# A change to a kernel

A Trainium2 kernel in Tile. Each change is traced through the code before it is run; then its result is given, and at the end why.

## The inputs

From the reference program:

~~~python
D_MODEL = 1024
BATCH = 1
SEQ = 1024
DEPTH = 1
GRID_W = 64
CTX_LEN = 256
S5_WIDTH = 512
S5_GROUP_CH = 16
S5_GROUPS = S5_WIDTH // S5_GROUP_CH
S5_STATE = 64
DT_MIN = 1e-3
DT_MAX = 1e-1
CONV_WIDTH = 512
CONV_K = 3
N_EXPERT_GROUPS = 4
EXPERTS_PER_GROUP = 8
N_EXPERTS = N_EXPERT_GROUPS * EXPERTS_PER_GROUP
EXPERT_FF = 512
TOP_K_IN_GROUP = 2
EXPERT_BLOCK = 128
IN_PROJ_WIDTH = S5_WIDTH + 3 * CONV_WIDTH + 2 * D_MODEL
ALPHA = (2.0 * DEPTH) ** 0.25
BETA = (8.0 * DEPTH) ** -0.25
LN_EPS = 1e-6
POS_BASE = 10000.0
kernel_name = 'hybrid_s5_shortconv_hmoe_prefix_block'
~~~

The reference program's inputs, by name, type and shape:

~~~text
x: float32 [1, 1024, 1024]
c: float32 [1, 1024]
ctx: float32 [1, 256, 1024]
c_ctx: float32 [1024]
w_ada: float32 [1, 1024, 6144]
b_ada: float32 [1, 6144]
w_in: float32 [1, 1024, 4096]
s5_log_dt_f: float32 [1, 32]
s5_a_re_f: float32 [1, 32, 64]
s5_a_im_f: float32 [1, 32, 64]
s5_b_re_f: float32 [1, 32, 64, 16]
s5_b_im_f: float32 [1, 32, 64, 16]
s5_c_re_f: float32 [1, 32, 16, 64]
s5_c_im_f: float32 [1, 32, 16, 64]
s5_log_dt_b: float32 [1, 32]
s5_a_re_b: float32 [1, 32, 64]
s5_a_im_b: float32 [1, 32, 64]
s5_b_re_b: float32 [1, 32, 64, 16]
s5_b_im_b: float32 [1, 32, 64, 16]
s5_c_re_b: float32 [1, 32, 16, 64]
s5_c_im_b: float32 [1, 32, 16, 64]
s5_d: float32 [1, 32, 16]
s5_w_glu_val: float32 [1, 512, 1024]
s5_w_glu_gate: float32 [1, 512, 1024]
conv_w: float32 [1, 3, 512]
conv_w_out: float32 [1, 512, 1024]
w_o: float32 [1, 1024, 1024]
ln1_g: float32 [1, 1024]
ln1_b: float32 [1, 1024]
router_w_group: float32 [1, 1024, 4]
router_b_group: float32 [1, 4]
router_w_expert: float32 [1, 1024, 32]
router_b_expert: float32 [1, 32]
exp_w_gate: float32 [1, 32, 1024, 512]
exp_w_up: float32 [1, 32, 1024, 512]
exp_w_down: float32 [1, 32, 512, 1024]
ln2_g: float32 [1, 1024]
ln2_b: float32 [1, 1024]
~~~

## The kernel

This version passes the check below. Parts that the changes do not touch are left out, as marked.

~~~python
import math
from itertools import count
from contextlib import ExitStack
import concourse.bass as bass
import concourse.tile as tile
from concourse import mybir
from concourse.masks import make_identity
from concourse._compat import with_exitstack
F32 = mybir.dt.float32
F32R = mybir.dt.float32r
BF16 = mybir.dt.bfloat16
I32 = mybir.dt.int32
AF = mybir.ActivationFunctionType
ALU = mybir.AluOpType
AX = mybir.AxisListType
PSUM = bass.MemoryType.PSUM
DRAM = bass.MemoryType.DRAM
P = 128
T = 1024
D = 1024
NT = T // P
NK = D // P
NE = 32
FF = 512
NPAIR = 16
CH = 8
NJ = T // CH
NJC = 32
ALPHA = 2.0 ** 0.25
EPS = 1e-6
SLOTS = 128
NB = 8
BIG = 128.0
HUGE = 1e30
MAGIC = 12582912.0
# ... lines 36 to 43 left out
def block_kernel(ctx: ExitStack, tc: tile.TileContext, I, out):
    nc = tc.nc
    V, S, G, PE = nc.vector, nc.scalar, nc.gpsimd, nc.tensor
    def pool(stack, name, bufs=1, **kw):
        return stack.enter_context(tc.tile_pool(name=name, bufs=bufs, reuse_waits="tile", **kw))
# ... lines 49 to 51 left out
    def dram(name, shape, dtype=F32):
        return scratch.tile(shape, dtype, tag=name, name=name)
    def sb(pl, name, shape, dtype=F32, **kw):
        return pl.tile(shape, dtype, tag=kw.pop("tag", name), name=name, **kw)
# ... lines 56 to 76 left out
    def split(hi, lo, src, eng=None):
        S.activation(hi, src, AF.Copy)
        (eng or V).tensor_tensor(lo, src, hi.bitcast(F32), op=ALU.subtract)
    def mm3(ps, a, b, first, last):
        PE.matmul(ps, a[0], b[0], start=first, stop=False)
        PE.matmul(ps, a[0], b[1], start=False, stop=False)
        PE.matmul(ps, a[1], b[0], start=False, stop=last)
    def ln_stats(pl, src):
        st = sb(pl, "st", [P, 2, 6])
        V.bn_stats(st[:, 0, :], src[:, 0:512])
        V.bn_stats(st[:, 1, :], src[:, 512:1024])
        mv = sb(pl, "mv", [P, 2])
        V.bn_aggr(mv, st)
        ve = sb(pl, "ve", [P, 1])
        V.tensor_scalar(ve, mv[:, 1:2], EPS, None, op0=ALU.add)
        rs = sb(pl, "rs", [P, 1])
        G.tensor_tensor(rs, ve, neghalf, op=ALU.pow)
        return mv[:, 0:1], rs
    mid = ExitStack()
    uj = sb(pool(mid, "uj"), "uj", [P, 32, CH, 16])
# ... lines 97 to 115 left out
    def prep_small(sp):
        sh = [P, 2, NPAIR]
        def t(name):
            return sb(sp, name, sh, bufs=1)
        sa = sb(sp, "sa", [P, 6, NPAIR], bufs=1)
        S.dma_start(sa, I["s5_a"])
# ... lines 122 to 126 left out
        def exp_to(o, x):
            V.tensor_scalar(x, x, 88.0, -87.0, op0=ALU.min, op1=ALU.max)
            yield
            V.tensor_scalar(kk, x, LOG2E, MAGIC, op0=ALU.mult, op1=ALU.add)
# ... lines 131 to 154 left out
        V.tensor_scalar(kk, th, INV2PI, MAGIC, op0=ALU.mult, op1=ALU.add)
        yield
        V.tensor_scalar(kk, kk, MAGIC, None, op0=ALU.subtract)
# ... lines 158 to 161 left out
        V.tensor_scalar(th, th, 0.5, None, op0=ALU.mult)
# ... lines 163 to 169 left out
        for n in range(5, 0, -1):
            sg = -1.0 if n % 2 else 1.0
            V.scalar_tensor_tensor(sn, sn, sg / math.factorial(2 * n + 1), t2, op0=ALU.add, op1=ALU.mult)
            yield
            V.scalar_tensor_tensor(cs, cs, sg / math.factorial(2 * n), t2, op0=ALU.add, op1=ALU.mult)
            yield
        V.scalar_tensor_tensor(t1, sn, 1.0, th, op0=ALU.add, op1=ALU.mult)
        yield
        V.tensor_scalar(cs, cs, 1.0, None, op0=ALU.add)
        yield
        V.scalar_tensor_tensor(sn, t1, 2.0, cs, op0=ALU.mult, op1=ALU.mult)
# ... lines 181 to 237 left out
        def bro(ap):
            return ap.unsqueeze(3).to_broadcast([P, 2, NPAIR, 16])
        bre, bim = sbm[:, 0:2], sbm[:, 2:4]
        for r, (x, y), op in ((0, (bre, bim), ALU.subtract), (1, (bim, bre), ALU.add)):
# ... lines 242 to 252 left out
    RW = {}
    def fetch(key, src, shape):
        RW[key] = sb(rawp, "raw", shape)
        ld(RW[key], src)
    PIECES = [x + 8 * y for x in range(8) for y in range(2)]
    XT = {}
    def load_x(key, src):
        XT[key] = sb(lp, "xt", [P, D], bufs=3)
        ld(XT[key], src)
# ... lines 262 to 267 left out
    def on_pe(n, w):
        for k in range(NK):
            PE.matmul(mt_ps[:, n, :], w[:, k, :], sc[:, k, :], start=(k == 0), stop=(k == NK - 1))
    def on_dve(n, w):
        acc = sb(lp, "acc", [P, 2, P])
        for k in range(NK):
            for v in range(2):
                if k == 0:
                    V.tensor_scalar(acc[:, v], w[:, 0, :], sc[:, 0, v:v + 1], None, op0=ALU.mult)
                else:
                    V.scalar_tensor_tensor(acc[:, v], w[:, k, :], sc[:, k, v:v + 1], acc[:, v], op0=ALU.mult, op1=ALU.add)
                yield
        for v in range(2):
            PE.matmul(mt_ps[:, n, v:v + 1], acc[:, v], ones, start=True, stop=True)
    small = prep_small(lp)
    for x, n in enumerate(PIECES):
        w = RW.pop(n)
        if x % 2 == 0:
            on_pe(n, w)
        else:
            for _ in on_dve(n, w):
                next(small, None)
        if x + 4 < len(PIECES):
            n = PIECES[x + 4]
            fetch(n, I["w_ada"][n], [P, NK, P])
        else:
            i = x + 4 - len(PIECES)
            fetch(("u", i), I["w_u"][i], [P, 2, 512])
# ... lines 296 to 298 left out
    for _ in small:
        pass
    bTb = bT.unsqueeze(2).to_broadcast([P, 16, 2])
    V.scalar_tensor_tensor(modT[:, 0:8], mt_ps[:, 0:8], 0.0, bTb[:, 0:8], op0=ALU.add, op1=ALU.add)
    V.scalar_tensor_tensor(modT[:, 8:16], mt_ps[:, 8:16], 1.0, bTb[:, 8:16], op0=ALU.add, op1=ALU.add)
    CO = T - 2 * P
    XN = {}
    def ln_a(key):
        xt = XT.pop(key)
        if type(key) is int:
            pp = sb(ps1, "pp", [P, 512])
            PE.matmul(pp, sel[:, key, :], cemb, start=True, stop=True)
            G.tensor_tensor(xt[:, 0:512], xt[:, 0:512], posr, op=ALU.add)
            V.tensor_add(xt[:, 512:1024], xt[:, 512:1024], pp)
            ld(xs_d[key], xt)
        mu, rs = ln_stats(lp, xt)
        XN[key] = sb(lp, "xn", [P, D])
        V.tensor_scalar(XN[key], xt, mu, rs, op0=ALU.subtract, op1=ALU.mult)
    def ln_b(key):
        xn = XN.pop(key)
        which, off = (0, key * P) if type(key) is int else (1, CO + key[1] * P)
        for q in range(2):
            pt = sb(ps1, "tp", [P, 4, P], bufs=3)
# ... lines 322 to 330 left out
            V.tensor_copy(a, tm)
            (G if q else V).tensor_tensor(b, tm, a.bitcast(F32), op=ALU.subtract)
    wuh = sb(wup, "wuh", [P, NK, 512], F32R)
    wul = sb(wup, "wul", [P, NK, 512], F32R)
    def split_u(i):
        split(wuh[:, 2 * i:2 * i + 2], wul[:, 2 * i:2 * i + 2], RW.pop(("u", i)), G)
    def gemm_x(i):
        pu = sb(ps1, "pu", [P, 512], bufs=2)
        for k in range(NK):
            mm3(pu, (hh[:, k, i * P:(i + 1) * P], hl[:, k, i * P:(i + 1) * P]), (wuh[:, k, :], wul[:, k, :]), k == 0, k == NK - 1)
        S.activation(uj[:, :, i, :], pu.rearrange("p (g c) -> p g c", c=16), AF.Copy)
    UT, UC = {}, {}
    def ctx_gemm(m):
        pu = sb(ps1, "pu", [P, 512], bufs=2)
        for k in range(NK):
            mm3(pu[:, 0:256], (wuh[:, k, m * P:(m + 1) * P], wul[:, k, m * P:(m + 1) * P]),
                (hh[:, k, CO:T], hl[:, k, CO:T]), k == 0, k == NK - 1)
        UT[m] = sb(lp, "ut", [P, 256])
        S.activation(UT[m], pu[:, 0:256], AF.Copy)
    def ctx_t1(m):
        UC[m] = sb(wup, "ucj", [NJC, 8, CH, 16], bufs=2)
        for q in range(2):
            pt = sb(ps1, "tp", [P, 4, P], bufs=3)
            for z in range(4):
                s_ = 4 * q + z
                PE.transpose(pt[0:NJC, z, :], UT[m][:, s_ * NJC:(s_ + 1) * NJC], ident)
            V.tensor_copy(UC[m][:, :, 4 * q:4 * q + 4, :].rearrange("p g s c -> p s g c"),
                          pt[0:NJC].rearrange("p s (g c) -> p s g c", c=16))
    def ctx_t2(m):
        pt = sb(ps1, "tp", [P, 512], bufs=3)
        for z in range(8):
            PE.transpose(pt[:, z * NJC:(z + 1) * NJC], UC[m][:, z].rearrange("p s c -> p (s c)"), ident[0:NJC, 0:NJC])
        split(uch[:, 8 * m:8 * m + 8], ucl[:, 8 * m:8 * m + 8], pt[:, 0:256].rearrange("p (a b) -> p a b", a=8))
    seq_x = [0, 1, ("c", 0), ("c", 1), 2, 3, 4, 5, 6, 7]
    src_x = [I["x"][k] if type(k) is int else I["ctx"][k[1]] for k in seq_x]
    load_x(seq_x[2], src_x[2])
    for i in range(4):
# ... lines 368 to 394 left out
    def ada_rest(q, pl, ps, tag, **kw):
# ... lines 396 to 401 left out
        pb = sb(ps, tag, [P, 512], **kw)
        PE.matmul(pb[0:1, 0:P], ones, acc, start=True, stop=True)
        br, mr = sb(pl, "br", [1, P]), sb(pl, "mr", [1, P])
        ld(br, I["b_ada"][0:1, 2048 + q * P:2048 + (q + 1) * P])
        V.tensor_add(mr, pb[0:1, 0:P], br)
        ld(mod_d[q // 8:q // 8 + 1, (q % 8) * P:(q % 8 + 1) * P], mr)
    def gemm_unit(u):
        w = sb(rawq, "raw", [P, NK, P])
        ld(w, I["w_r"][u])
        wh, wl = sb(wq, "wh", [P, NK, P], F32R), sb(wq, "wl", [P, NK, P], F32R)
        split(wh, wl, w, G)
        pg = [sb(ps2, f"g{n}", [P, 512], bufs=2) for n in range(2)]
        for n in range(2):
            for k in range(NK):
                mm3(pg[n], (wh[:, k, :], wl[:, k, :]), (hh[:, k, n * 512:(n + 1) * 512], hl[:, k, n * 512:(n + 1) * 512]),
                    k == 0, k == NK - 1)
        return pg
    def merge_unit(u):
        pg = gemm_unit(12 + u)
        for n in range(2):
            sg = sb(sgp, "sg", [P, 512])
            S.activation(sg, pg[n], AF.Sigmoid)
            S.dma_start(sig_d[u, :, n * 512:(n + 1) * 512], sg)
# ... lines 425 to 434 left out
    QN = 4
    full = [P, QN, CH, 16]
    def cmul(eng, n, q, tab, d, lo, a, b, c_, d_, op_re, op_im):
        sl = slice(QN * q, QN * q + QN)
        def pw(r):
            return tab[:, d, r, sl, lo:lo + CH].unsqueeze(3).to_broadcast(full)
        def mt(ap):
            return ap[:, sl].unsqueeze(2).to_broadcast(full)
        re, im, x, y = (sb(sp, f"c{n}{z}", full) for z in "rixy")
        eng.tensor_tensor(re, pw(0), mt(a), op=ALU.mult)
# ... lines 445 to 448 left out
        eng.tensor_tensor(im, im, y, op=op_im)
        return re, im
    def store(dst, hi, lo):
        for n, s_ in enumerate((hi, lo)):
            ld(dst(n), s_.bitcast(F32))
    def prep_v(q, d):
        tab, lo = (pd, 1) if d == 0 else (pa, 0)
        br, bi = bb[:, 0, d], bb[:, 1, d]
        vv = cmul(V, 0, q, tab, d, lo, br, bi, bi, br, ALU.subtract, ALU.add)
        for r in range(2):
            pt = sb(ps2, "t", [P, 4, P], bufs=4)
            for z in range(4):
                PE.transpose(pt[:, z, :], vv[r][:, z].rearrange("p a b -> p (a b)"), ident)
            svh, svl = sb(sp, "svh", [P, 8, 64], F32R, bufs=2), sb(sp, "svl", [P, 8, 64], F32R, bufs=2)
            split(svh, svl, pt.rearrange("p z (g n) -> p (z g) n", g=2))
            dr = (2 * d + r) * 64
            store(lambda n: w_d[n, 8 * q:8 * q + 8, :, dr:dr + 64].rearrange("g s n -> s g n"), svh, svl)
    def prep_r(q):
# ... lines 467 to 476 left out
        for z in range(QN):
            for n, (d, r) in enumerate(((0, 0), (0, 1), (1, 0), (1, 1))):
                PE.matmul(k0[:, z, :], bps[d][:, r, z, :], (scm[:, d] if r == 0 else ncim[:, d])[:, QN * q + z, :],
                          start=(n == 0), stop=(n == 3))
        dd = sb(sp, "dd", [32, QN, 16])
# ... lines 482 to 484 left out
        for d in range(2):
            tab, lo = (pa, 1) if d == 0 else (pd, 0)
            cr, ci, ni = scm[:, d], scm[:, 2 + d], ncim[:, d]
            rr = cmul(G if d else V, d, q, tab, d, lo, cr, ci, ni, cr, ALU.subtract, ALU.subtract)
            pk = sb(ps2, "t", [P, 4, P], bufs=4)
            for z in range(4):
                for r in range(2):
                    PE.matmul(pk[0:32, z, :], bps[d][:, r, z, :],
                              rr[r][:, z].rearrange("p a b -> p (a b)"), start=(r == 0), stop=(r == 1))
            dst = kk[:, :, 9:17, :] if d == 0 else kk[:, :, 0:8, :]
            S.activation(dst, pk[0:32].rearrange("p a (t c) -> p a t c", t=CH), AF.Copy)
            for r in range(2):
                rh, rl = (sb(sp, f"r{x}", [P, QN, P], F32R, bufs=2) for x in "hl")
                split(rh, rl, rr[r].rearrange("p q a b -> p q (a b)"), G if r else V)
                store(lambda n: r_d[n, sl, :, 2 * d + r, :].rearrange("q p t -> p q t"), rh, rl)
        kh, kl = (sb(sp, f"k{x}", [32, QN, 272], F32R) for x in "hl")
        split(kh, kl, kk.rearrange("p q t c -> p q (t c)"))
        store(lambda n: k_d[n, sl].rearrange("q p x -> p q x"), kh, kl)
    def prep_m():
        for s in range(CH):
            for n in range(2):
                ld(w_d[n, :, s * 16:(s + 1) * 16, 256:384],
                   k_d[n].rearrange("q (h c) x -> (q h) c x", h=2)[:, :, (8 - s) * 16:(16 - s) * 16])
# ... lines 508 to 521 left out
    def s5_in(pr):
# ... lines 523 to 534 left out
        for h in range(2):
            g = 2 * pr + h
            pv = sb(ps2, "t", [P, 512], bufs=4)
            mm3(pv[:, 0:384], (uh[:, h, :], ul[:, h, :]), (wh[:, h, :], wl[:, h, :]), True, True)
            S.activation(vj[:, :, h, :], pv[:, 0:256].rearrange("p (a b) -> p a b", a=4), AF.Copy)
            V.tensor_copy(uj[:, g].rearrange("p s c -> p (s c)"), pv[:, 256:384])
            pc = sb(ps2, "t", [P, 512], bufs=4)
            mm3(pc[0:NJC, 0:256], (uch[:, g, :], ucl[:, g, :]), (wh[:, h, 0:256], wl[:, h, 0:256]), True, True)
            V.tensor_copy(vjc[:, :, h, :], pc[0:NJC, 0:256].rearrange("p (a b) -> p a b", a=4))
        pv = sb(ps2, "t", [P, 4, P], bufs=4)
# ... lines 545 to 548 left out
        for d in range(2):
            for src, dst, n in ((pv, vs, NJ), (pc, vc, NJC)):
                s_ = src[:, 2 * d:2 * d + 2, :]
                o_ = dst[:, 1:n + 1, :].rearrange("p j (d r q) -> p d r q j", d=2, r=2)[:, d, :, pr, :]
                if n == NJ:
                    S.activation(o_, s_ if d == 0 else s_[:, :, ::-1], AF.Copy)
                else:
                    V.tensor_copy(o_, s_ if d == 0 else s_[:, :, ::-1])
    def scan_step(buf, i):
        cur = buf[:, i, :].rearrange("p (d r q) -> p d r q", d=2, r=2)
        new = buf[:, i + 1, :].rearrange("p (d r q) -> p d r q", d=2, r=2)
        a = sb(s5w, "sa1", [P, 2, 2, NPAIR], bufs=2)
        b = sb(s5w, "sa2", [P, 2, 2, NPAIR], bufs=2)
        V.tensor_tensor(a, cur, ca, op=ALU.mult)
        V.tensor_tensor(b, cur[:, :, ::-1, :], cb, op=ALU.mult)
        V.tensor_tensor(new, new, a, op=ALU.add)
        V.tensor_tensor(new, new, b, op=ALU.add)
    def conv_unit(m):
# ... lines 567 to 577 left out
        L = T - P
        V.scalar_tensor_tensor(ac[:, P:T], v[:, 0:L], w0, ac[:, P:T], op0=ALU.mult, op1=ALU.add)
        V.scalar_tensor_tensor(ac[:, 0:L], v[:, P:T], w2, ac[:, 0:L], op0=ALU.mult, op1=ALU.add)
        def edge(t_, t0):
            return t_[:, t0 * P:(t0 + 1) * P].rearrange("p (r j) -> p r j", j=8)
        a0, a7, v0, v7 = edge(ac, 0), edge(ac, 7), edge(v, 0), edge(v, 7)
        V.scalar_tensor_tensor(a0[:, :, 1:8], v7[:, :, 0:7], w0, a0[:, :, 1:8], op0=ALU.mult, op1=ALU.add)
# ... lines 585 to 630 left out
        py = sb(ps2, "t", [P, 512], bufs=4)[:, 0:256]
# ... lines 632 to 670 left out
    vals = sb(late, "vals", [P, NT, 2, 6], BF16)
    iota = sb(late, "iota", [P, 2 * P])
    bigp = pool(ctx, "big", NT)
    MG = [sb(bigp, "raw", [P, 2, NK, P], F32R) for _ in range(NT)]
    ph4 = ExitStack()
    vp = pool(ph4, "va", side="right")
    gw = pool(ph4, "gw", 2, side="right")
    gt = pool(ph4, "gt", 2, side="right")
    ps4 = pool(ph4, "ps4", space=PSUM)
    vh, vl = sb(vp, "vh", [P, 4, T], F32R), sb(vp, "vl", [P, 4, T], F32R)
    for m in range(4):
        vb = sb(gt, "vb", [P, T], bufs=1)
        ld(vb, vb_d[m])
        split(vh[:, m], vl[:, m], vb, G)
    for m in range(NK):
        ws = []
        for x, nm in enumerate(("w_val", "w_gate", "w_cout")):
            w = sb(gw, "gr", [P, 4, P], bufs=3)
            ld(w, I[nm][m])
            a, b = sb(gw, f"wh{x}", [P, 4, P], F32R), sb(gw, f"wl{x}", [P, 4, P], F32R)
            split(a, b, w, G)
            ws.append((a, b))
        for n in range(2):
            c = slice(n * 512, (n + 1) * 512)
            sga, sgb = sb(gt, "sga", [P, 512]), sb(gt, "sgb", [P, 512])
            ld(sga, sig_d[m, :, c])
            ld(sgb, sig_d[8 + m, :, c])
            po, pv, pg = (sb(ps4, t_, [P, 512], bufs=2) for t_ in ("po", "pv", "pg"))
            for ps_, (a, b), (rh, rl) in ((po, ws[2], (vh, vl)), (pg, ws[1], (yh, yl)), (pv, ws[0], (yh, yl))):
                for k in range(4):
                    mm3(ps_, (a[:, k, :], b[:, k, :]), (rh[:, k, c], rl[:, k, c]), k == 0, k == 3)
            sgm = sb(gt, "sgm", [P, 512])
            S.activation(sgm, pg, AF.Sigmoid)
            G.tensor_tensor(sgm, sgm, sga, op=ALU.mult)
            V.tensor_mul(sgb, po, sgb)
            V.tensor_mul(sga, pv, sgm)
            V.tensor_add(sga, sga, sgb)
            for z in range(4):
                split(MG[4 * n + z][:, 0, m, :], MG[4 * n + z][:, 1, m, :], sga[:, z * P:(z + 1) * P])
        ada_rest(16 + 2 * m, gt, ps4, "ab")
        ada_rest(17 + 2 * m, gt, ps4, "ab")
    OW = {}
    def fetch_o(i):
        OW[i] = sb(owp, "ow", [P, D])
        ld(OW[i], I["w_o"][i])
    for i in range(2):
        fetch_o(i)
    ld(g2, mod_d[0].partition_broadcast(P))
    ph4.close()
    yo.close()
    BATCHES = ((0, 4), (4, 2), (6, 1), (7, 1))
    POOL_LO = ((1, 1), (3, 1), (4, 1), (5, 1))
    ph5 = ExitStack()
    op = pool(ph5, "wo", side="right")
    o2 = pool(ph5, "o2", 2, side="right")
    q1 = pool(ph5, "rq", side="right")
    ps5 = pool(ph5, "ps5", space=PSUM)
    lg = sb(q1, "lg", [P, NT, 36])
    NX = 3
    gpool = pool(ctx, "gran")
    xgs = [sb(gpool, "xg0", [P, D])]
    G.memset(xgs[0], 0.0)
    hip, lop = pool(ctx, "hi", NK), pool(ctx, "lo", NK)
    def granule(dtype=F32R, x=0):
        a, b = (hip, lop) if x < NK else (hi2, lo2)
        return sb(a, "hi", [P, D], dtype), sb(b, "lo", [P, D], dtype)
    WO = [granule() for _ in range(NK)]
    for i in range(NK):
        w = OW.pop(i)
        (V if i % 2 else G).tensor_tensor(w, w, g2, op=ALU.mult)
        split(*WO[i], w)
        if i + 2 < NK:
            fetch_o(i + 2)
    bc = {}
    for n, nm in ((1, "sh2"), (2, "sc2")):
        bc[nm] = sb(op, nm, [P, D])
        ld(bc[nm], mod_d[n].partition_broadcast(P))
    V.tensor_scalar(bc["sc2"], bc["sc2"], 1.0, None, op0=ALU.add)
    ld(g2, mod_d[3].partition_broadcast(P))
    l1g, l1b = sb(op, "l1g", [P, D]), sb(op, "l1b", [P, D])
    ld(l1g, I["ln1_g"].partition_broadcast(P))
    ld(l1b, I["ln1_b"].partition_broadcast(P))
    rw = sb(op, "rw", [P, NK, 36])
    ld(rw, I["w_rt"])
    rb = sb(op, "rb", [P, 36])
    ld(rb, I["b_rt"].partition_broadcast(P))
    ii = sb(q1, "ii", [P, 2 * P], I32)
    G.iota(ii, [[1, 2 * P]], base=0, channel_multiplier=0)
    V.tensor_copy(iota, ii)
    i128 = sb(q1, "i128", [P, 8])
    V.tensor_scalar(i128, iota[:, 0:8], -BIG, None, op0=ALU.add)
    io8 = iota[:, 0:8]
    pid = sb(q1, "pid", [P, 1], I32)
    G.iota(pid, [[0, 1]], base=0, channel_multiplier=1)
    pidf = sb(q1, "pidf", [P, 1])
    V.tensor_copy(pidf, pid)
    lt = sb(q1, "lt", [P, P], BF16)
    V.tensor_scalar(lt, iota[:, 0:P], pidf, None, op0=ALU.is_gt)
    onb = sb(q1, "onb", [P, P], BF16)
    V.memset(onb, 1.0)
    mb = sb(q1, "mb", [P, NT, NE], BF16)
    V.tensor_scalar(vals[:, :, :, 0].rearrange("p a b -> p (a b)"), pidf.to_broadcast([P, 2 * NT]), 1.0, None, op0=ALU.add)
    V.tensor_copy(vals[:, :, :, 1], iota[:, 0:NT].unsqueeze(2).to_broadcast([P, NT, 2]))
    V.tensor_copy(vals[:, :, :, 2], iota[:, 0:2].unsqueeze(1).to_broadcast([P, NT, 2]))
    def pick(pl, i, eng=V):
        rr = sb(pl, "rr", [P, 2, 6, NE], BF16, bufs=2)
        return rr, eng.tensor_tensor(rr, k2[:, i].unsqueeze(2).to_broadcast([P, 2, 6, NE]),
                                   vals[:, i].unsqueeze(3).to_broadcast([P, 2, 6, NE]), op=ALU.mult)
    def place(pl, i, b0, rr, ps):
        oa = sb(pl, "oa", [P, 2, 2 * P], BF16, bufs=2)
        cols = iota.unsqueeze(1).to_broadcast([P, 2, 2 * P])
        pos = rank[:, i].unsqueeze(2).to_broadcast([P, 2, 2 * P])
        if b0:
            yield V.scalar_tensor_tensor(oa, cols, float(SLOTS * b0), pos, op0=ALU.add, op1=ALU.is_equal)
        else:
            yield V.tensor_tensor(oa, cols, pos, op=ALU.is_equal)
        for x in range(2):
            for b in range(2):
                PE.matmul(ps[b], oa[:, x, b * P:(b + 1) * P], rr[:, x].rearrange("p f e -> p (f e)"),
                          start=(i == 0 and x == 0 and b == 0), stop=(i == NT - 1 and x == 1 and b == 1))
    def decode(pl, ps, out, ints):
        for b in range(2):
            v = ps[b].rearrange("p (f e) -> p f e", f=6)
            u = sb(pl, f"u{b}", [P, 6, NE], bufs=1)
            V.tensor_copy(u, v)
            V.scalar_tensor_tensor(u[:, 0], u[:, 1], float(P), u[:, 0], op0=ALU.mult, op1=ALU.add)
            for dst in (out, ints) if ints is not None else (out,):
                V.tensor_scalar(dst[:, b, :, 0], u[:, 0], -1.0, None, op0=ALU.add)
            yield
            V.scalar_tensor_tensor(u[:, 2], u[:, 2], float(T), u[:, 0], op0=ALU.mult, op1=ALU.add)
            for dst in (out, ints) if ints is not None else (out,):
                V.tensor_scalar(dst[:, b, :, 1], u[:, 2], -1.0, None, op0=ALU.add)
            V.tensor_tensor(u[:, 3], u[:, 3], u[:, 4], op=ALU.add)
            V.tensor_tensor(out[:, b, :, 2], u[:, 3], u[:, 5], op=ALU.add)
    misc = sb(ps5, "misc", [P, 512])
    tabs = sb(ps5, "tabs", [P, 512])
    tabp = [tabs[:, b * 192:(b + 1) * 192] for b in range(2)]
    STOP = object()
    def route(i0, n, split_at=False):
        def t(name, *w):
            full_ = sb(q1, name, [P, 4] + list(w))
            return full_[:, 0:n]
        def bro(ap, w):
            return ap.to_broadcast([P, n, w])
        def first_max(src, w, mx, oh):
            io = i128[:, 0:w].unsqueeze(1).to_broadcast([P, n, w])
            tmp, idx = t(f"tmp{w}", w), t(f"idx{w}", 1)
            yield V.tensor_reduce(mx, src, axis=AX.X, op=ALU.max)
            yield V.tensor_tensor(tmp, src, bro(mx, w), op=ALU.is_equal)
            yield V.scalar_tensor_tensor(tmp, tmp, -BIG, io8[:, 0:w].unsqueeze(1).to_broadcast([P, n, w]), op0=ALU.mult, op1=ALU.add)
            yield V.tensor_reduce(idx, tmp, axis=AX.X, op=ALU.min)
            yield V.tensor_tensor(oh, io, bro(idx, w), op=ALU.is_equal)
        ts = slice(i0, i0 + n)
        gl, el = lg[:, ts, 0:4], lg[:, ts, 4:36]
        gm, go, m1, o1, m2, o2_ = t("gm", 1), t("go", 4), t("m1", 1), t("o1", 8), t("m2", 1), t("o2", 8)
        yield from first_max(gl, 4, gm, go)
        es4, es, e2 = t("es4", 4, 8), t("es", 8), t("e2", 8)
        yield V.tensor_tensor(es4, el.rearrange("p n (g e) -> p n g e", g=4), go.unsqueeze(3).to_broadcast([P, n, 4, 8]), op=ALU.mult)
        yield V.tensor_reduce(es, es4.rearrange("p n g e -> p n e g"), axis=AX.X, op=ALU.add)
        yield from first_max(es, 8, m1, o1)
        yield V.scalar_tensor_tensor(e2, o1, -HUGE, es, op0=ALU.mult, op1=ALU.add)
        yield from first_max(e2, 8, m2, o2_)
        for x, o_ in enumerate((o1, o2_)):
            yield V.tensor_tensor(k2[:, ts, x].rearrange("p n (g e) -> p n g e", g=4), go.unsqueeze(3).to_broadcast([P, n, 4, 8]),
                                  o_.unsqueeze(2).to_broadcast([P, n, 4, 8]), op=ALU.mult)
        yield V.tensor_tensor(mb[:, ts], k2[:, ts, 0], k2[:, ts, 1], op=ALU.add)
        pr = misc[:, 128:128 + 4 * NE].rearrange("p (n e) -> p n e", e=NE)
        ge, w1, w2, rs = t("ge", 4), t("w1", 2), t("w2", 2), t("rs", 1)
        yield V.tensor_tensor(ge, gl, bro(gm, 4), op=ALU.subtract)
        yield V.tensor_tensor(w1[:, :, 0:1], m2, m1, op=ALU.subtract)
        S.activation(ge, ge, AF.Exp)
        S.activation(w1[:, :, 1:2], w1[:, :, 0:1], AF.Exp)
        if split_at:
            yield None
            yield STOP
        for i in range(n):
            PE.matmul(pr[:, i, :], lt, mb[:, i0 + i, :], start=True, stop=(i0 + i == 0))
            for j in range(i0 + i):
                PE.matmul(pr[:, i, :], onb, mb[:, j, :], start=False, stop=(j == i0 + i - 1))
        if split_at:
            yield STOP
        k2r = t("k2r", 2, NE)
        yield V.tensor_tensor(k2r, k2[:, ts], pr[:, 0:n].unsqueeze(2).to_broadcast([P, n, 2, NE]), op=ALU.mult)
        yield V.tensor_reduce(rank[:, ts], k2r, axis=AX.X, op=ALU.add)
        yield V.memset(w1[:, :, 0:1], 1.0)
        yield V.tensor_reduce(rs, w1, axis=AX.X, op=ALU.add)
        gs = t("gs", 1)
        yield V.tensor_reduce(gs, ge, axis=AX.X, op=ALU.add)
        yield V.tensor_tensor(rs, rs, gs, op=ALU.mult)
        yield V.reciprocal(rs, rs)
        yield V.tensor_tensor(w1, w1, bro(rs, 2), op=ALU.mult)
        yield V.tensor_copy(vals[:, ts, :, 3], w1)
        yield V.tensor_tensor(w2, w1, vals[:, ts, :, 3], op=ALU.subtract)
        yield V.tensor_copy(vals[:, ts, :, 4], w2)
        yield V.tensor_tensor(vals[:, ts, :, 5], w2, vals[:, ts, :, 4], op=ALU.subtract)
    def tables(i0, n, eng):
        for i in range(i0, i0 + n):
            rr, op_ = pick(q1, i, eng)
            yield op_
            yield from place(q1, i, 0, rr, tabp)
    def affine(dst, src, mu, rs, gain, bias, eng):
        V.scalar_tensor_tensor(dst, src, mu, gain, op0=ALU.subtract, op1=ALU.mult)
        if eng is V:
            V.scalar_tensor_tensor(dst, dst, rs, bias, op0=ALU.mult, op1=ALU.add)
        else:
            S.activation(dst, dst, AF.Copy, scale=rs)
            G.tensor_tensor(dst, dst, bias, op=ALU.add)
    def gemm_o(i, mid=()):
        pm = [sb(ps5, f"pm{n}", [P, 512], bufs=2) for n in range(2)]
        for k in range(NK):
            if k == 5:
                for f in mid:
                    f()
            for n in range(2):
                mm3(pm[n], (MG[i][:, 0, k, :], MG[i][:, 1, k, :]),
                    [w[:, n * 512:(n + 1) * 512] for w in WO[k]], k == 0, k == NK - 1)
        return pm
    TT, X1, H2, XA_ = {}, {}, {}, {}
    def load_xa(i):
        XA_[i] = sb(owp, "ow", [P, D])
        ld(XA_[i], xs_d[i])
    def stats(src, out):
        st = sb(o2, "st", [P, 2, 6], bufs=4)
        for n in range(2):
            V.bn_stats(st[:, n, :], src[:, n * 512:(n + 1) * 512])
            yield
        mv = sb(o2, "mv", [P, 2], bufs=4)
        V.bn_aggr(mv, st)
        yield
        ve = sb(o2, "ve", [P, 1], bufs=4)
        V.tensor_scalar(ve, mv[:, 1:2], EPS, None, op0=ALU.add)
        yield
        rs = sb(o2, "rs", [P, 1], bufs=4)
        G.tensor_tensor(rs, ve, neghalf, op=ALU.pow)
        out.extend((mv[:, 0:1], rs))
    def stage_a(i, eng):
        pm = PM.pop(i)
        xa = XA_.pop(i)
        tt = sb(o2, "tt", [P, D])
        for n in range(2):
            c = slice(n * 512, (n + 1) * 512)
            V.scalar_tensor_tensor(tt[:, c], xa[:, c], ALPHA, pm[n], op0=ALU.mult, op1=ALU.add)
            yield
        o = []
        yield from stats(tt, o)
        X1[i] = sb(o2, "x1", [P, D])
        affine(X1[i], tt, *o, l1g, l1b, eng)
        yield
        ld(x1_d[i], X1[i])
    def stage_b(i, eng):
        x1 = X1.pop(i)
        o = []
        yield from stats(x1, o)
        h2 = H2[i] = sb(o2, "h2", [P, D])
        affine(h2, x1, *o, bc["sc2"], bc["sh2"], eng)
        yield
        ld(h2_d[i * P:(i + 1) * P, :], h2)
    def stage_c(i):
        ht = sb(o2, "ht", [P, NK, P], bufs=1)
        h2 = H2.pop(i)
        for q in range(2):
            pt = sb(ps5, "tp", [P, 4, P], bufs=2)
            for z in range(4):
                PE.transpose(pt[:, z, :], h2[:, (4 * q + z) * P:(4 * q + z + 1) * P], ident)
            S.activation(ht[:, 4 * q:4 * q + 4], pt, AF.Copy)
        pl = misc[:, 36 * (i % 3):36 * (i % 3) + 36]
        for k in range(NK):
            PE.matmul(pl, ht[:, k, :], rw[:, k, :], start=(k == 0), stop=(k == NK - 1))
        return pl
    def logits(i, pl):
        V.tensor_add(lg[:, i, :], pl, rb)
        yield
    def chain(*gens):
        for g in gens:
            yield from g
    def weave(main, side, lead=0):
        for _ in range(lead):
            next(main, None)
        live = [main, side]
        while live:
            for g in list(live):
                if next(g, live) is live:
                    live.remove(g)
    RAW = {}
    seq = [8 * (x % 4) + x // 4 for x in range(NE)]
    order = []
    for e in range(NE + 1):
        order += [(e, 0), (e, 1), (e - 1, 4), (e - 1, 5), (e, 2), (e, 3)]
    ahead = iter([x for x in order if 0 <= x[0] < NE])
    def dma_w():
        x = next(ahead, None)
        if x is not None:
            RAW[x] = sb(bigp, "raw", [P, 2 * D])
            ld(RAW[x], I["w_exp"][seq[x[0]], x[1]])
    mw = ExitStack()
    mw.enter_context(tc.manual_schedule())
    GR = []
    SP = {}
    gi = count(NK)
    def first_hi(x):
        i, n = divmod(x, 2)
        GR.append(granule())
        S.activation(GR[x][0], RAW[0, i][:, n * D:(n + 1) * D], AF.Copy)
    def first_lo(x, eng):
        i, n = divmod(x, 2)
        eng.tensor_tensor(GR[x][1], RAW[0, i][:, n * D:(n + 1) * D], GR[x][0].bitcast(F32), op=ALU.subtract)
        SP[0, i, n] = GR[x]
    load_xa(0)
    PM = {}
    none = iter(())
    PL = {}
    def until_stop(g):
        for x in g:
            if x is STOP:
                return
            yield x
    def put_c(i):
        PL[i] = stage_c(i)
    r0 = route(0, 4, True)
    for s in range(NT):
        if s + 1 < NT:
            load_xa(s + 1)
        mid = [lambda i=s - 2: put_c(i)] if s >= 2 else []
        if s == 6:
            mid.append(lambda: [x for x in until_stop(r0)])
        PM[s] = gemm_o(s, mid)
        if s > 0:
            dma_w()
        m = []
        if s >= 1:
            m.append(stage_a(s - 1, V))
        if s >= 2:
            m.append(logits(s - 2, PL[s - 2]))
        if s >= 1:
            m.append(stage_b(s - 1, V if s == 7 else G))
        weave(chain(*m), until_stop(r0) if s == 5 else none, 8)
        if s == 6:
            for _ in r0:
                pass
    dma_w()
    pl6 = stage_c(6)
    for x in range(4):
        first_hi(x)
    weave(chain(stage_a(7, V), stage_b(7, V)), chain(logits(6, pl6), route(4, 3), tables(0, 4, G), tables(4, 3, V)), 7)
    for x in range(2):
        first_lo(x, G)
    pl7 = stage_c(7)
    for x in range(4, 8):
        first_hi(x)
    weave(chain(logits(7, pl7), route(7, 1), tables(7, 1, V)), none)
    dec = decode(q1, tabp, tbf, tbi)
    next(dec)
    for _ in dec:
        pass
    pc = misc[:, 128:128 + NE]
    for i in range(NT):
        PE.matmul(pc, onb, mb[:, i, :], start=(i == 0), stop=(i == NT - 1))
    V.tensor_scalar(nbi, pc, 127.0, None, op0=ALU.add)
    V.tensor_scalar(nbi, nbi, 7, None, op0=ALU.logical_shift_right)
    V.tensor_reduce(nbm, nbi, axis=AX.X, op=ALU.max)
    by_seq = nbi.rearrange("p (g m) -> p m g", g=4)
    nbs = sb(q1, "nbs", [P, NE], I32)
    V.tensor_copy(nbs.rearrange("p (m g) -> p m g", g=4), by_seq)
    V.tensor_tensor(nbp[:, 0:NE - 1], nbs[:, 0:NE - 1], nbs[:, 1:NE], op=ALU.max)
    ph5.close()
    mg.close()
    mo = ExitStack()
    psm = pool(mo, "psm", space=PSUM)
    xgp = pool(mo, "xg", side="right")
    ws_ = ExitStack()
    wk = pool(ws_, "wk", side="right")
    hi2, lo2 = pool(mo, "hi2", 2), pool(mo, "lo2", 2)
    xos = [sb(xgp, f"xo{i}", [P, D]) for i in range(2)]
    xgs += [sb(xgp, f"xg{i}", [P, D]) for i in range(1, NX)]
    def spl(e, i, parts=(0, 1), refill=True):
        if e >= NE:
            return
        for n in parts:
            a, b = granule(x=next(gi) % (NK + 2))
            split(a, b, RAW[e, i][:, n * D:(n + 1) * D], G if (i, n) in POOL_LO else V)
            SP[e, i, n] = (a, b)
        if 1 in parts:
            del RAW[e, i]
            if refill:
                dma_w()
    def piece(e, i, k, n):
        z, w = n * k // D, n * k % D
        return tuple(t_[:, w:w + n] for t_ in SP[e, i, z])
    def gather(xg, e, b):
        if e < NE:
            G.indirect_dma_start(out=xg, out_offset=None, in_=h2_d,
                                 in_offset=bass.IndirectOffsetOnAxis(ap=tbi[:, b, seq[e], 0:1], axis=0),
                                 bounds_check=T - 1, oob_is_err=False)
    def xhalf(xg, q, nm="x"):
        x = q if nm == "x" else 0
        xh, xl = sb(wk, f"{nm}h{x}", [P, 4, P], F32R), sb(wk, f"{nm}l{x}", [P, 4, P], F32R)
        pt = sb(psm, "tp", [P, 4, P], bufs=2)
        for z in range(4):
            PE.transpose(pt[:, z, :], xg[:, (4 * q + z) * P:(4 * q + z + 1) * P], ident)
        split(xh, xl, pt)
        return xh, xl
    def part(e, q, o, xs, ps_):
        for z in range(4):
            mm3(ps_, (xs[0][:, z, :], xs[1][:, z, :]), piece(e, 2 * q + o, z, FF), q == 0 and z == 0, q == 1 and z == 3)
    def act(pgu, nm="sg"):
        sg = sb(wk, nm, [P, FF])
        S.activation(sg, pgu[0], AF.Silu)
        V.tensor_mul(sg, sg, pgu[1])
        return sg
    def hsplit(hf, a="hh", b="hl"):
        a, b = sb(wk, a, [P, 4, P], F32R), sb(wk, b, [P, 4, P], F32R)
        pt = sb(psm, "tp", [P, 4, P], bufs=2)
        for k in range(4):
            PE.transpose(pt[:, k, :], hf[:, k * P:(k + 1) * P], ident)
        split(a, b, pt)
        return a, b
    def down(e, hs, py):
        for k in range(4):
            w = piece(e, 4 + k // 2, k % 2, D)
            for n in range(2):
                c = slice(n * 512, (n + 1) * 512)
                mm3(py[n], (hs[0][:, k, :], hs[1][:, k, :]), (w[0][:, c], w[1][:, c]), k == 0, k == 3)
    def emit(py, e, b):
        yt = sb(wk, "yt", [P, D])
        for n in range(2):
            c = slice(n * 512, (n + 1) * 512)
            V.scalar_tensor_tensor(yt[:, c], py[n], tbf[:, b, seq[e], 2:3], g2[:, c], op0=ALU.mult, op1=ALU.mult)
        G.indirect_dma_start(out=y_d, out_offset=bass.IndirectOffsetOnAxis(ap=tbi[:, b, seq[e], 1:2], axis=0),
                             in_=yt, in_offset=None, bounds_check=2 * T - 1, oob_is_err=False)
    def over(e, q, banks):
        xs = xhalf(xos[e % 2], q, "o")
        for o in range(2):
            part(e, q, o, xs, banks[o])
    full = xgs[0][:, 0:NB * NE * 3].rearrange("p (b e f) -> p b e f", b=NB, e=NE)
    def more(e, banks):
        sh = sb(wk, "shift", [P, NB - 2, 3])
        V.tensor_copy(tbf[:, 1, seq[e], :], full[:, 2, seq[e], :])
        V.tensor_copy(tbi[:, 1, seq[e], :], full[:, 2, seq[e], :])
        V.tensor_copy(sh[:, 0:NB - 3], full[:, 3:NB, seq[e], :])
        V.tensor_copy(full[:, 2:NB - 1, seq[e], :], sh[:, 0:NB - 3])
        gather(xos[0], e, 1)
        def tr(src, nm, n):
            o = sb(wk, nm, [P, 4, P])
            pt = sb(psm, "tp", [P, 4, P], bufs=2)
            for z in range(4):
                PE.transpose(pt[:, z, :], src[:, (4 * n + z) * P:(4 * n + z + 1) * P], ident)
            S.activation(o, pt, AF.Copy)
            return o
        for q in range(2):
            xt = tr(xos[0], "xf", q)
            for o in range(2):
                for z in range(4):
                    PE.matmul(banks[o], xt[:, z, :], wf[2 * (2 * q + o) + z // 2][:, (z % 2) * FF:(z % 2 + 1) * FF],
                              start=(q == 0 and z == 0), stop=(q == 1 and z == 3))
        ht = tr(act(banks, "so"), "xf", 0)
        for k in range(4):
            for n in range(2):
                PE.matmul(ybank[n], ht[:, k, :], wf[8 + k][:, n * 512:(n + 1) * 512],
                          start=(k == 0), stop=(k == 3))
        emit(ybank, e, 1)
    NBV = {}
    def get_nb(e):
        if e not in NBV:
            NBV[e] = load_nb(e)
        return NBV[e]
    def load_pair(e):
        return nc.values_load(nbp[0:1, e:e + 1], min_val=0, max_val=NB)
    def load_nb(e):
        return nc.values_load(nbi[0:1, seq[e]:seq[e] + 1] if e >= 0 else nbm[0:1, :], min_val=0, max_val=NB)
    GU = [[sb(psm, f"{x}{i}", [P, FF]) for x in "gu"] for i in range(2)]
    ybank = [sb(psm, f"y{n}", [P, 512]) for n in range(2)]
    gather(xgs[0], 0, 0)
    for x in xgs[1:] + xos:
        G.memset(x, 0.0)
    for e in range(1, NX):
        gather(xgs[e], e, 0)
    for x in range(2, 8):
        first_lo(x, V if x < 6 else G)
    for i in range(4):
        del RAW[0, i]
        dma_w()
    for e in range(2):
        nb = get_nb(e)
        with tc.If(nb > 1):
            gather(xos[e], e, 1)
    XA = xhalf(xgs[0], 0)
    XB = xhalf(xgs[0], 1)
    gather(xgs[0], NX, 0)
    for o in range(2):
        part(0, 0, o, XA, GU[0][o])
    nb = get_nb(0)
    with tc.If(nb > 1):
        over(0, 0, GU[1])
    spl(1, 0)
    for e in range(NE):
        nxt = e + 1 < NE
        A, B = GU[e % 2], GU[(e + 1) % 2]
        part(e, 1, 0, XB, A[0])
        if nxt:
            XA = xhalf(xgs[(e + 1) % NX], 0)
        part(e, 1, 1, XB, A[1])
        spl(e + 1, 1)
        with tc.If(get_nb(e) > 1):
            over(e, 1, B)
            sgo = act(B, "so")
        sg = act(A)
        spl(e, 4)
        if nxt:
            part(e + 1, 0, 0, XA, B[0])
        hs = hsplit(sg)
        spl(e, 5)
        if nxt:
            XB = xhalf(xgs[(e + 1) % NX], 1)
            gather(xgs[(e + 1) % NX], e + 1 + NX, 0)
            part(e + 1, 0, 1, XA, B[1])
        with tc.If((load_pair(e) if nxt else get_nb(e)) > 1):
            with tc.If(get_nb(e) > 1):
                h_ = hsplit(sgo, "oh0", "ol0")
                banks = [sb(psm, "tp", [P, 512], bufs=2) for _ in range(2)]
                down(e, h_, banks)
                emit(banks, e, 1)
            if nxt:
                with tc.If(get_nb(e + 1) > 1):
                    over(e + 1, 0, A)
        down(e, hs, ybank)
        spl(e + 1, 2)
        spl(e + 1, 3)
        emit(ybank, e, 0)
        spl(e + 2, 0)
        if e + 2 < NE:
            with tc.If(get_nb(e + 2) > 1):
                gather(xos[e % 2], e + 2, 1)
    XL = []
    for i in range(4):
        XL.append(sb(bigp, "raw", [P, 2, D]))
        ld(XL[i], x1_d[2 * i:2 * i + 2].rearrange("t p d -> p t d"))
    l2 = sb(bigp, "raw", [P, 2, D])
    ld(l2[:, 0], I["ln2_g"].partition_broadcast(P))
    ld(l2[:, 1], I["ln2_b"].partition_broadcast(P))
    wf = sum([list(granule(F32)) for _ in range(6)], [])
    nbx = load_nb(-1)
    with tc.If(nbx > 2):
        tp = [ybank[0][:, b * 192:(b + 1) * 192] for b in range(2)]
        for b0 in range(2, NB, 2):
            for i in range(NT):
                rr, _ = pick(wk, i)
                for _ in place(wk, i, b0, rr, tp):
                    pass
            for _ in decode(wk, tp, full[:, b0:b0 + 2], None):
                pass
        for e in range(NE):
            nb = load_nb(e)
            with tc.If(nb > 2):
                for i in range(12):
                    ld(wf[i], I["w_exp"][seq[e], i // 2, :, (i % 2) * D:(i % 2 + 1) * D])
                with tc.For_i(2, nb, 1):
                    more(e, GU[0])
    mw.close()
    ws_.close()
    tl_ = pool(mo, "tail", 2, side="right")
    for i in range(NT):
        ys_ = granule(F32)
        for n, y in enumerate(ys_):
            ld(y, y_d[n * T + i * P:n * T + (i + 1) * P, :])
        xa = XL[i // 2][:, i % 2]
        ya, x2 = sb(tl_, "ya", [P, D]), sb(tl_, "x2", [P, D])
        G.tensor_tensor(ya, ys_[0], ys_[1], op=ALU.add)
        V.scalar_tensor_tensor(ya, xa, ALPHA, ya, op0=ALU.mult, op1=ALU.add)
        mu, rs = ln_stats(tl_, ya)
        affine(x2, ya, mu, rs, l2[:, 0], l2[:, 1], V)
        S.dma_start(out[i], x2)
    mo.close()
def _layout(inputs):
    import numpy as np
    f = {k: np.asarray(v) for k, v in inputs.items()}
    c = np.ascontiguousarray
    o = {}
    o["x"] = c(f["x"][0].reshape(NJ, CH, D).transpose(1, 0, 2))
    o["ctx"] = c(f["ctx"][0].reshape(NJC, CH, D).transpose(1, 0, 2).reshape(2, P, D))
    o["cvec"] = c(np.stack([f["c"][0].reshape(NK, P), f["c_ctx"].reshape(NK, P)], -1).transpose(1, 0, 2))
    o["w_ada"] = c(f["w_ada"][0].reshape(NK, P, 48, P).transpose(2, 1, 0, 3))
    o["b_ada"] = c(f["b_ada"])
    o["b_adaT"] = c(f["b_ada"][0, :2048].reshape(16, P).T)
    w = f["w_in"][0]
    o["w_u"] = c(w[:, :512].reshape(4, 2, P, 512).transpose(0, 2, 1, 3))
    o["w_r"] = c(w[:, 512:].reshape(NK, P, 28, P).transpose(2, 1, 0, 3))
    def hn(a):
        return a.reshape((NPAIR, P) + a.shape[2:]).swapaxes(0, 1)
    a = []
    for nm in ("s5_a_re", "s5_a_im"):
        a += [hn(f[f"{nm}_{d}"][0]) for d in "fb"]
    a += [hn(np.repeat(f[f"s5_log_dt_{d}"][0][:, None], 64, 1)) for d in "fb"]
    o["s5_a"] = c(np.stack(a, 1))
    o["s5_b"] = c(np.stack([hn(f[f"s5_b_{r}_{d}"][0]) for r in ("re", "im") for d in "fb"], 1))
    o["s5_c"] = c(np.stack([hn(f[f"s5_c_{r}_{d}"][0].transpose(0, 2, 1)) for r in ("re", "im") for d in "fb"], 1))
    o["s5_d"] = c(f["s5_d"][0].reshape(NPAIR, 32).T)
    o["conv_w"] = c(f["conv_w"][0].reshape(3, 4, P).transpose(2, 0, 1))
    for n, k in (("w_val", "s5_w_glu_val"), ("w_gate", "s5_w_glu_gate"), ("w_cout", "conv_w_out")):
        o[n] = c(f[k][0].reshape(4, P, NK, P).transpose(2, 1, 0, 3))
    o["w_o"] = c(f["w_o"][0].reshape(NK, P, D))
    for n in ("ln1_g", "ln1_b", "ln2_g", "ln2_b"):
        o[n] = c(f[n][0])
    o["w_rt"] = c(np.concatenate([f["router_w_group"][0], f["router_w_expert"][0]], 1).reshape(NK, P, 36).transpose(1, 0, 2))
    o["b_rt"] = c(np.concatenate([f["router_b_group"][0], f["router_b_expert"][0]]))
    ex = np.empty((NE, 6, P, 2048), f["exp_w_gate"].dtype)
    for x, n in enumerate(("exp_w_gate", "exp_w_up")):
        ex[:, x:4:2] = f[n][0].reshape(NE, 2, 4, P, FF).transpose(0, 1, 3, 2, 4).reshape(NE, 2, P, 2048)
    ex[:, 4:6] = f["exp_w_down"][0].reshape(NE, 2, 2, P, D).transpose(0, 1, 3, 2, 4).reshape(NE, 2, P, 2048)
    o["w_exp"] = ex
    q = D // 4
    omega = (1.0 / (np.float32(10000.0) ** (np.arange(q, dtype=np.float32) / np.float32(q)))).astype(np.float32)
    r = np.arange(16, dtype=np.float32)[:, None] * omega
    cl = np.arange(64, dtype=np.float32)[:, None] * omega
    o["posr"] = c(np.repeat(np.concatenate([np.sin(r), np.cos(r)], -1), 8, 0))
    o["cemb"] = np.concatenate([np.sin(cl), np.cos(cl)], -1)
    sel = np.zeros((64, CH, NJ), np.float32)
    for s in range(CH):
        sel[8 * (np.arange(NJ) % 8) + s, s, np.arange(NJ)] = 1.0
    o["sel"] = sel
    o["eye"] = np.concatenate([np.eye(16, dtype=np.float32)] * 2)
    return o
def _build(nc, arrays):
    I = {n: nc.dram_tensor(f"in_{n}", a.shape, mybir.dt.from_np(a.dtype), kind="ExternalInput").ap()
         for n, a in arrays.items()}
    out = nc.dram_tensor("out_0", (NT, P, D), F32, kind="ExternalOutput").ap()
    with tile.TileContext(nc) as tc:
        block_kernel(tc, I, out)
def kernel(**inputs):
    import numpy as np
    import concourse.bacc as _bacc
    from concourse.bass_utils import run_bass_kernel_spmd as _run
    arrays = _layout(inputs)
    nc = _bacc.Bacc("TRN2", target_bir_lowering=False, num_devices=1)
    _build(nc, arrays)
    r = _run(nc, [{f"in_{n}": a for n, a in arrays.items()}], core_ids=[0])
    o = r.results[0]["out_0"]
    return np.ascontiguousarray(o.transpose(1, 0, 2)).reshape(1, T, D)
~~~

## The check

Each version is built for the chip and then run in the instruction-level simulator with its race detector on. The run must end, and the outputs must be finite and agree with the reference within bounds. A version can fail by a data race, a semaphore race, a deadlock, NaN or inf, wrong values, a read of memory that it has not written, or a refusal by the build. The simulator fills memory that was never written with NaN and refuses most reads of bytes that still belong to an earlier tile. Tile gives a tile its slot at its first write; tiles of one tag take their slots in the order in which the code first writes them, while other ready work may be reordered; a deadlock over slots is found when the kernel is built. The race detector takes semaphore waits and drains, with what follows from them, as order. Queue order serves between TensorE's matmuls and transposes, except in the row-tile case below; on another engine it does not order a compute instruction's write after an earlier compute instruction's read, whatever the distance. It also counts as data races, when nothing orders them, two engines on one PSUM bank and 32-partition quadrant, reads included; two matmuls from different row tiles of one tiling mode into one bank and quadrant; and two Pool instructions in which different Q7 cores both read or both write the same 16 partitions, the cores being counted from each operand's start partition. A wait on an engine's compute instruction covers its earlier compute instructions. Most reads of SBUF or PSUM bytes last written under another tensor's name are refused, padding included.

## Change 1, to the kernel above

~~~diff
--- before.py
+++ after.py
@@ -808,8 +808,8 @@
     STOP = object()
     def route(i0, n, split_at=False):
         def t(name, *w):
-            full_ = sb(q1, name, [P, 4] + list(w))
-            return full_[:, 0:n]
+            m = min(n, 2) if n < 3 else 4
+            return sb(q1, f"{name}_{m}", [P, m] + list(w))[:, 0:n]
         def bro(ap, w):
             return ap.to_broadcast([P, n, w])
         def first_max(src, w, mx, oh):
@@ -1011,13 +1011,18 @@
     pl6 = stage_c(6)
     for x in range(4):
         first_hi(x)
-    weave(chain(stage_a(7, V), stage_b(7, V)), chain(logits(6, pl6), route(4, 3), tables(0, 4, G), tables(4, 3, V)), 7)
-    for x in range(2):
-        first_lo(x, G)
+    r1 = route(4, 3, True)
+    weave(chain(stage_a(7, V), stage_b(7, V)), chain(logits(6, pl6), until_stop(r1)), 7)
     pl7 = stage_c(7)
     for x in range(4, 8):
         first_hi(x)
-    weave(chain(logits(7, pl7), route(7, 1), tables(7, 1, V)), none)
+    for x in range(3):
+        first_lo(x, G)
+    weave(chain(logits(7, pl7), route(7, 1)), chain(until_stop(r1), r1, tables(4, 3, V), tables(0, 4, G)))
+    for _ in tables(7, 1, V):
+        pass
+    for x in range(3, 5):
+        first_lo(x, G)
     dec = decode(q1, tabp, tbf, tbi)
     next(dec)
     for _ in dec:
@@ -1139,13 +1144,12 @@
         return nc.values_load(nbi[0:1, seq[e]:seq[e] + 1] if e >= 0 else nbm[0:1, :], min_val=0, max_val=NB)
     GU = [[sb(psm, f"{x}{i}", [P, FF]) for x in "gu"] for i in range(2)]
     ybank = [sb(psm, f"y{n}", [P, 512]) for n in range(2)]
-    gather(xgs[0], 0, 0)
     for x in xgs[1:] + xos:
         G.memset(x, 0.0)
-    for e in range(1, NX):
+    for e in range(NX):
         gather(xgs[e], e, 0)
-    for x in range(2, 8):
-        first_lo(x, V if x < 6 else G)
+    for x in range(5, 8):
+        first_lo(x, V if x < 7 else G)
     for i in range(4):
         del RAW[0, i]
         dma_w()
~~~

### Trace

1. Hunks in order.
 - Hunk 1 alters `t` in `route`: tiles of pool `q1` get tag `name_m` and shape `[P, m, ...]`, with m = 4 for n = 3 or 4 and m = 1 for n = 1.
 - Hunk 2 splits `route(4, 3)` at its STOPs as `r1`, moves its second part next to `route(7, 1)`, and moves `first_lo` 2 to 4 earlier. It also changes the order of the `tables` calls to (4,3), (0,4), (7,1). It touches PSUM tiles `misc` and `tabs`, and `mb`, `k2`, `rank`, `vals`, `GR`.
 - Hunk 3 moves the gather into `xgs[0]` behind the memsets and leaves `first_lo` 5 to 7 there. It touches `xgs`, `GR`, `RAW`.

2. Hunk 1, shapes. For n = 4, m = 4 and the slice is 0:4. For n = 3, m = 4 and the slice is 0:3. For n = 1, `min(1, 2)` = 1 and the slice is 0:1.
 All uses inside `route` broadcast from `[P, n, w]`, so the operands keep their shapes. `route(7, 1)` now has its own tiles, so its interleaving with `r1` shares no `_4` temporary.
 Within one route `tmp8` and `idx8` are taken again by the second `first_max`, after the reads of the first have been issued. The extra bytes are small: the largest are `k2r_1` (64 floats, 256 bytes) and `es4_1` (128 bytes). The total of SBUF cannot be formed from the printed lines.

3. Hunk 2, first weave. `until_stop(r1)` follows `logits(6, pl6)`. It advances through the `first_max` calls, `k2[:, 4:7]`, `mb[:, 4:7]` and the two `AF.Exp`, then `yield None`, then STOP.
 `weave` removes a generator only when `next(g, live) is live`, so None does not end it. Returning from `until_stop` does not close `r1`, because the name still holds it. So `mb[:, 4:7]` is written in program order before the second weave, and `route(7, 1)` can read `mb` 0 to 6.

4. Second weave, PSUM region `pr`. Both routes use `misc[:, 128:...]`. Can the matmuls of `route(7, 1)` replace the counts of tiles 4 to 6 before `k2r` reads them?
 Trip 1 of main issues `V.tensor_add(lg[:, 7, :], pl, rb)`. Trip 1 of side resumes `r1` after the first STOP: it issues all `pr` matmuls (i = 0..2, with j up to 3, 4, 5) and reaches the second STOP, on which `until_stop` returns without a yield. The chain goes straight on to `r1`, whose next instruction is `V.tensor_tensor(k2r, ..., pr[:, 0:n] ...)`.
 So the read of `pr` is issued in trip 1. Main needs over twenty more trips before its own matmuls. The tile dependencies then order the later write after that read.
 The three groups in `misc` each open with `start=True` and finish before the next opens, so clearing the bank's bits harms none of them. `pl7` sits in columns 36:72 (7 % 3 = 1) and its group is complete; only bits are cleared, not data.

5. Second weave, `vals` and `rank`. `r1` writes `rank[:, 4:7]` and `vals[:, 4:7, :, 3:6]` to its end before `tables(4, 3, V)` starts in the same chain. `route(7, 1)` writes index 7 only, and `tables(7, 1, V)` runs after the whole weave. These reads have their writers.

6. `tables` and `tabs`. `place` issues, for x and b in 0..1, a matmul into `ps[b]` with `start=(i == 0 and x == 0 and b == 0)`. `tabp[0]` is columns 0:192 and `tabp[1]` is columns 192:384 of `tabs`, which is one bank. Exactly one matmul of all 32 carries the start flag, and the code relies on it being the first one in the bank.
 Before the change the order was i = 0,1,2,3,4,5,6,7. What is it now? The side chain is `chain(until_stop(r1), r1, tables(4, 3, V), tables(0, 4, G))`, so it is i = 4,5,6,0,1,2,3, and then 7.

7. By hand over the new order. The schedule is manual, and matmuls write PSUM in issue order by the Trainium skill's PSUM page.
 - i = 4, x = 0, b = 0: start is False. No start has yet been issued into `tabs`, so the product is added to whatever an earlier owner left where the bit is set, and overwrites where it is clear.
 - i = 4 to 6: twelve matmuls, all with start False, collect tiles 4 to 6 in columns 0:384.
 - i = 0, x = 0, b = 0: start is True. The PSUM page of the Trainium skill says that a matmul with `first_mm` clears the bits of the whole 2 KiB bank over the quadrants written and overwrites its own output. Columns 0:192 now hold tile 0 alone.
 - i = 0, x = 0, b = 1: start is False, but the bits of columns 192:384 were just cleared, so this overwrites as well.
 - i = 0, x = 1 and i = 1, 2, 3, 7: these add.
 At the end `tabs` holds tiles 0, 1, 2, 3 and 7. Every contribution of tiles 4, 5 and 6 is gone. No dependency can undo this, since it follows from program order.

8. Consequence. `decode` gives each slot of a token in tiles 4 to 6 a sum of 0, so `tbi` holds -1 and `tbf` a weight of 0, as in an empty slot. `nbi` still counts these tokens because it comes from `mb`.
 `emit` scatters rows of `yt` to `y_d` at `tbi[..., 1]`. Rows 512 to 895 and 1536 to 1919 of `y_d` therefore have no scatter. In the passing order every row of 2T is named by exactly one slot, so no zero fill is needed; none is printed, though the setup of the DRAM scratch is partly left out.
 The tail runs `ld(y, y_d[n * T + i * P:...])` for i = 4, 5, 6 and adds both halves into `ya`, then `x2`, then `out[i]`. Memory never written holds NaN in the simulator, so the rows of `y_d` read for output tiles 4 to 6 hold NaN.

9. Does the stale start of step 7 fail earlier? The accumulation at i = 4 reads bank bytes of a former `ps4` or earlier tile where bits are set. If the simulator counts an accumulation as a read of another tile's bytes, it refuses there. The start at i = 0, if the run gets there, overwrites those values before `decode` reads them. The printed lines do not settle that.

10. Hunk 2 and 3, `first_lo`. `GR[x]` for x = 4..7 is filled by `first_hi` before `first_lo(4)` onward. All eight calls, 0–2, 3–4 and 5–7, are made once, before `del RAW[0, i]`. G or V on SBUF operands is legal.

11. Hunk 3, gather. `xgs[0]` was memset when it was created, and the memsets cover `xgs[1:]`, so each buffer is initialised before its gather. The order among gathers of e = 0, 1, 2 stays the same, and `xhalf(xgs[0], 0)` still comes later. No fault here.

12. Weighing. The reversed `tables` order loses three of eight token tiles on every schedule. The most likely visible result is NaN from the `y_d` rows that nothing writes. A refusal at the unstarted accumulation (G) comes second, and finite wrong values (F) would follow if an unseen line zeroes `y_d`. The forecast is failure with NaN.

Verdict before the run: it produces NaN or inf (chance of passing: 3 in 100).

### Result

The version read memory that it had not written, or went out of bounds.

~~~text
RuntimeError: Attempt to read data for psum tensor tabs_7828 (id: 355) accessed memory that's potentially conflicting with
  - po_7621 (line 55, id: 349)
~~~

## Trying a fix

Steps 6, 7 and 9 found this fault. `tabs_7828` (id 355) is the bank that the first matmul, for i = 4, enters with start False; its accumulation reads bytes of the earlier `po_7621` (line 55, id 349). The start belongs on tile 4 when `b0` is 0.

~~~diff
--- before.py
+++ after.py
@@ -788,5 +788,5 @@
             for b in range(2):
                 PE.matmul(ps[b], oa[:, x, b * P:(b + 1) * P], rr[:, x].rearrange("p f e -> p (f e)"),
-                          start=(i == 0 and x == 0 and b == 0), stop=(i == NT - 1 and x == 1 and b == 1))
+                          start=(i == (0 if b0 else 4) and x == 0 and b == 0), stop=(i == NT - 1 and x == 1 and b == 1))
     def decode(pl, ps, out, ints):
         for b in range(2):
~~~

For `b0` = 0 the order is 4, 5, 6, 0, 1, 2, 3, 7, so the start now falls on the first of the 32 matmuls and the stop stays on the last. The overflow calls have `b0` of 2 or more and still start at tile 0. No tile or byte is added. What remains is a second fault that the refusal hid, in the paused routes or the later gather; the code shows none. Chance of passing: 88 in 100.

The patched version passed the check.

The run confirms that the flag on tile 4 removes the refusal and that no further fault shows in the simulator; the patched version was not run on a chip. The patch cures the fault, adds no order and gives up no part of the change. Its constant 4 ties the flag to the present order of the `tables` calls. The overflow calls start at tile 0 and need no mending. The three hunks were tested only together.

## Why change 1 failed

By the Trainium skill's PSUM page, a matmul without `first_mm` adds where the bit is set. Before the change `tables(0, 4, G)` came first, so the flagged matmul opened the bank.

A chip would be harmed too (not run): the late start at i = 0 clears the bank's bits, so tile 0 overwrites columns 0:384 and tiles 4 to 6 are lost.

The trace in hindsight. The forecast of NaN was wrong in kind, though the cause was found. Steps 6 and 7 decided it and hold.

Step 9 left open whether the accumulation counts as a read of another tile's bytes, and the run answers that it does. Step 12 is false in "The most likely visible result is NaN": the run stops at the accumulation, earlier than any `y_d` read, and the refusal that it ranked second is the result.

Step 8's NaN in the rows of `y_d` was not reached by the run, and rests on there being no zero fill of `y_d` in the lines left out.

To carry over. When a change reorders calls that accumulate into one PSUM bank under a single start flag, check that the matmul carrying `start=True` is still the first issued there, since its flag here depends on the index and not on the order.
